# RMS-normalised mixing, squared-ReLU feed-forward and gated-embedding layer over five token tiles

A Trainium2 kernel in raw Bass for eight cores, and a series of changes to it. Each change is traced through the code, then its result is given.

Each core handles 2080 tokens as five tiles of 416 columns, the first with 16 halo columns, with the 1024 channels laid out as eight blocks of 128 partitions. A norm squares `X`, sums over the channels with a matmul against `ones` into a PSUM bank, and turns the sum into a factor on ScalarE and VectorE. That factor is applied where matmul results leave PSUM, because `xg` has multiplied only the gains into the bf16 operand `HBUF`. Mixing, feed-forward and gating add their results back into `X`, and `y` or `finish` scales `X` for the store. `Prog` records each instruction with the keys it reads and writes, `place` notes which keys overlap in the SBUF arena, and `nextbank` hands out PSUM banks that are not in `kept`.

## The inputs

The reference program's inputs, by name, type and shape, before any split over the cores:

~~~text
x_prompt: float32 [1, 16384, 1024]
x_sample: float32 [8, 32, 1024]
state_conv: float32 [1, 8, 2, 512]
state_pool: float32 [1, 8, 15, 512]
p_prompt: float32 [1, 1, 16384, 256]
p_sample: float32 [1, 8, 32, 256]
g_mix: float32 [1, 1024]
w_in: float32 [1, 1024, 2048]
w_conv: float32 [1, 3, 512]
w_pool: float32 [1, 4, 128, 128]
pool_scale: float32 [1, 512]
w_out: float32 [1, 1024, 1024]
g_mlp: float32 [1, 1024]
w_up: float32 [1, 1024, 4096]
w_down: float32 [1, 4096, 1024]
g_ple: float32 [1, 1024]
w_ple: float32 [1, 256, 1024]
w_ple_gate: float32 [1, 1024, 1024]
g_final: float32 [1024]
~~~

## The kernel

This version passes the check below. Parts that the changes do not touch are left out, as marked.

~~~python
import numpy as np
import concourse.bass as bass
import concourse.mybir as mybir
from concourse.bass_utils import run_bass_kernel_spmd
F32 = mybir.dt.float32
BF16 = mybir.dt.bfloat16
AF = mybir.ActivationFunctionType
ALU = mybir.AluOpType
NCORES = 8
D = 1024
KD = 8
NPT = 2048
NSAMP = 32
NTOK = NPT + NSAMP
NHALO = 16
NT = 5
TN = NTOK // NT
TW0 = TN + NHALO
LASTP = TN - NSAMP
DFF = 4096
NB = 8
FB = DFF // NB
EPS = 1e-6
WINDOWS = (2, 4, 8, 16)
ARENA_BYTES = 212736
ZORDER = [("u", 0), ("u", 1), ("u", 2), ("u", 3), ("v", 0), ("v", 1), ("c", 0), ("c", 1), ("b", 0), ("b", 1),
          ("v", 2), ("v", 3), ("c", 2), ("c", 3), ("b", 2), ("b", 3)]
ZBASE = {"b": 0, "c": 512, "v": 1024, "u": 1536}
CHUNK_COLS = tuple(ZBASE[kind] + 128 * c for kind, c in ZORDER[::2])
CHUNK_OF = {zc: (i // 2, i % 2) for i, zc in enumerate(ZORDER)}
NCST = 16 + 64 + 68 + 32
# ... lines 32 to 34 left out
class Prog:
    ENGS = ("pe", "act", "dve", "pool", "sp")
    def __init__(self, nc):
        self.nc = nc
        self.nodes = []
        self.wr = {}
        self.rd = {}
        self.where = {}
        self.near = {}
        self._cms = []
        self.esem = {e: self._new_sem("s_" + e) for e in ("pe", "act", "dve", "pool")}
    def _new_sem(self, name):
        cm = self.nc.semaphore(name)
        h = cm.__enter__()
        self._cms.append(cm)
        return h
    def close(self):
        for cm in reversed(self._cms):
            cm.__exit__(None, None, None)
    def place(self, key, off, nbytes):
        lo, hi = off, off + nbytes
        mine = []
        for k, (a, b) in self.where.items():
            if a < hi and lo < b:
                mine.append(k)
                self.near[k].append(key)
        assert key not in self.where, key
        self.where[key] = (lo, hi)
        self.near[key] = mine
    def _note(self, engs, fns, cost, reads, writes):
# ... lines 65 to 82 left out
        return n
    def op(self, engs, fns, cost, reads=(), writes=(), table=None):
        if not isinstance(engs, tuple):
            engs = (engs,)
        if not isinstance(fns, (list, tuple)):
            fns = [fns]
        n = self._note(engs, list(fns), cost if isinstance(cost, tuple) else (cost,) * len(engs), reads, writes)
        n.table = table
        return n
    def dma(self, queue, fn, kb, reads=(), writes=(), store=False, after=()):
        n = self._note((queue,), [fn], (0.7,), reads, writes)
        n.preds.update(after)
        n.dma, n.flight, n.store = True, kb / 330.0, store
        n.sem = self._new_sem("d%d" % n.i)
        return n
# ... lines 98 to 208 left out
    def emit(self, block):
# ... lines 210 to 217 left out
        def run(e):
            def body(h):
                seen = {}
                for n in self.order[e]:
# ... lines 222 to 233 left out
                    for f in n.fns:
                        last = f(h)
                    last.then_inc(n.sem, 16 if n.dma else 1)
                if e == "sp":
                    for n in self.nodes:
# ... lines 239 to 246 left out
class Bump:
    def __init__(self, base, limit):
        self.p = base
        self.limit = limit
    def take(self, nbytes):
        nbytes = (nbytes + 63) // 64 * 64
        o = self.p
        self.p += nbytes
        assert self.p <= self.limit, ("SBUF arena overflow", self.p, self.limit)
        return o
def c_act(n):
    return 0.12 + 0.00094 * n
def c_dve(n):
    return 0.15 + 0.00105 * n
def c_acts(n):
    return 0.20 + 0.00097 * n
def c_dves(n):
    return 0.20 + 0.0014 * n
def c_dve2(n):
    return 0.15 + 0.0014 * n
def c_pool(n):
    return 0.12 + 0.0022 * n
def c_pools(n):
    return 0.10 + 0.00105 * n
def c_pe(n):
    return 0.0025 + n / 2400.0
def build_program(debug=False):
    nc = bass.Bass("TRN2", target_bir_lowering=False)
    def din(name, shape):
        return nc.dram_tensor(name, list(shape), F32, kind="ExternalInput").ap()
    def dout(name, shape):
        return nc.dram_tensor(name, list(shape), F32, kind="ExternalOutput").ap()
    xt0 = din("xt0", (128, KD * TW0)); xt = din("xt", (NT - 1, 128, KD * TN))
    ppt = din("ppt", (NT, 128, 2 * TN))
    cstd = din("cst", (128, NCST))
# ... lines 282 to 287 left out
    arena_cm = nc.sbuf_tensor("arena", [128, ARENA_BYTES // 4], F32)
    arena = arena_cm.__enter__()
    ps_cms = [nc.psum_tensor("ps%d" % i, [128, 512], F32) for i in range(8)]
    PS = [cm.__enter__() for cm in ps_cms]
    pg = Prog(nc)
    def vf32(off, n):
        return arena[:, off // 4: off // 4 + n]
    def vbf(off, n):
        return arena[:, off // 4: off // 4 + n // 2].bitcast(BF16)
    ACCB = 6
    bankrot, kept = [0], {ACCB, ACCB + 1}
    def nextbank():
        while bankrot[0] % 8 in kept:
            bankrot[0] += 1
        b = bankrot[0] % 8
        bankrot[0] += 1
        return b
    per = Bump(0, ARENA_BYTES)
    W = [TW0] + [TN] * (NT - 1)
    X = []
    for t in range(NT):
        o = per.take(KD * W[t] * 4)
        X.append(vf32(o, KD * W[t]).rearrange("p (k n) -> p k n", k=KD))
        for k in range(KD):
            pg.place(("x", t, k), o + k * W[t] * 4, W[t] * 4)
    HBUF, H_o = [], []
    for i in range(3):
        H_o.append(per.take(KD * TW0 * 2))
    o = per.take(NCST * 4); cst = vf32(o, NCST); pg.place(("cst",), o, NCST * 4)
    ccol = cst[:, 0:16]
    invc = cst[:, 16:80].rearrange("p (g n) -> p g n", g=4)
    sthist = cst[:, 80:148].rearrange("p (c n) -> p c n", c=4)
    gcol = cst[:, 148:180].rearrange("p (g k) -> p g k", g=4)
    o = per.take(512); ones = vf32(o, 128); pg.place(("ones",), o, 512)
    o = per.take(64); epsb = vf32(o, 16); pg.place(("epsb",), o, 64)
    o = per.take(KD * TW0 * 4); SQA = vf32(o, KD * TW0)
    SQ = SQA.rearrange("p (k n) -> p k n", k=KD)
    for q in range(4):
        pg.place(("sq", 0, q), o + q * 2 * TW0 * 4, 2 * TW0 * 4)
    for k in range(KD):
        pg.place(("sqk", k), o + k * TW0 * 4, TW0 * 4)
    RT, RT_o = [], []
    for i in range(4):
        o = per.take(TW0 * 4); RT.append(vf32(o, TW0)); pg.place(("rt", i), o, TW0 * 4); RT_o.append(o)
    RM = []
    for t in range(NT):
        o = per.take(TN * 4); RM.append(vf32(o, TN)); pg.place(("rm", t), o, TN * 4)
    wout_o = per.take(16384)
    wout = vbf(wout_o, 8192).rearrange("p (h k n) -> p h k n", h=2, k=KD)
    for h in range(2):
        pg.place(("wout", h), wout_o + h * 8192, 8192)
    win_o = per.take(32768)
    win = vbf(win_o, 16384).rearrange("p (h k n) -> p h k n", h=8, k=KD)
    for h in range(8):
        pg.place(("win", h), win_o + h * 4096, 4096)
    R0 = per.p
    r = Bump(R0, ARENA_BYTES)
    MIX = []
    mix_o = r.p
    for w in range(2):
        o = r.take(KD * TN * 2)
        MIX.append(vbf(o, KD * TN).rearrange("p (k n) -> p k n", k=KD))
        for k in range(KD):
            pg.place(("mix", w, k), o + k * TN * 2, TN * 2)
    o = r.take(1024); wpl = vbf(o, 512).rearrange("p (g n) -> p g n", g=4); pg.place(("wpl",), o, 1024)
    class Ctx:
        pass
    def make_ctx(tag, n):
# ... lines 356 to 359 left out
        def piece(name, k, size, dt=4):
            o = c.off[name] = r.take(k * size * dt)
            for i in range(k):
                pg.place((name, tag, i), o + i * size * dt, size * dt)
            v = vf32(o, k * size) if dt == 4 else vbf(o, k * size)
            return v.rearrange("p (k n) -> p k n", k=k)
        c.U = piece("U", 4, n + 15)
# ... lines 367 to 370 left out
        c.dT = piece("dT", 4, n, 2)
        c.so = vf32(so_o, 68).rearrange("p (c n) -> p c n", c=4); pg.place(("so", tag), so_o, 272)
        return c
    so_o = r.take(68 * 4)
    CP = make_ctx("p", TN)
    CS = make_ctx("s", NSAMP)
    up_o = [win_o, win_o + 16384]
    UPB = [vbf(q, 4096).rearrange("p (k n) -> p k n", k=KD) for q in up_o]
    DNB = [vbf(q + 8192, 4096).rearrange("p (k n) -> p k n", k=4) for q in up_o]
    for i in range(2):
        pg.place(("up", i), up_o[i], 8192)
        pg.place(("dn", i), up_o[i] + 8192, 8192)
    wgate = vbf(wout_o, 8192).rearrange("p (k n) -> p k n", k=KD); pg.place(("wgate",), wout_o, 16384)
    FT, TMP = [], []
    NFT, NTMP = 4, 6
    for w in range(NFT):
        o = mix_o + ((w + 2) % 4) * 4 * TN * 2
        FT.append(vbf(o, 4 * TN).rearrange("p (k n) -> p k n", k=4))
        for k in range(4):
            pg.place(("fT", w, k), o + k * TN * 2, TN * 2)
    H_o.append(CP.off["U"])
    H_o.append(CP.off["U"] + KD * TN * 2)
    for i in range(5):
        w = TW0 if i < 3 else TN
        HBUF.append(vbf(H_o[i], KD * w).rearrange("p (k n) -> p k n", k=KD))
        for k in range(KD):
            pg.place(("H", i, k), H_o[i] + k * w * 2, w * 2)
    q = Bump(H_o[4] + KD * TN * 2, ARENA_BYTES)
    for s in range(NTMP):
        o = q.take(TN * 4); TMP.append(vf32(o, TN)); pg.place(("tmp", s), o, TN * 4)
    o = q.take(4096); wple = vbf(o, 2048).rearrange("p (k n) -> p k n", k=2); pg.place(("wple",), o, 4096)
    PT = []
    for s in range(2):
        o = q.take(2 * TN * 2); PT.append(vbf(o, 2 * TN).rearrange("p (k n) -> p k n", k=2)); pg.place(("pT", s), o, 2 * TN * 2)
    HA = (0, 1, 0, 1, 0)
    HB = (2, 1, 0, 3, 4)
    def xs(t, k, full=False):
        return X[t][:, k, :] if full or t else X[0][:, k, NHALO:TW0]
    def hs(t, k):
        return HBUF[HB[t]][:, k, 0:TN]
    rtrot = [0]
    class Norm:
        def __init__(self, t, stage):
            self.t, self.g, self.full = t, stage, stage == 0
            self.n = W[t] if self.full else TN
        def xg(self):
            t, g, n = self.t, self.g, self.n
            i = (HA if self.full else HB)[t]
            for k in range(KD):
                pg.op("act", lambda e, k=k: e.activation(out=HBUF[i][:, k, 0:n], in_=xs(t, k, self.full), func=AF.Copy,
                                                         scale=gcol[:, g, k:k + 1]),
                      c_acts(n), reads=[("x", t, k), ("cst",)], writes=[("H", i, k)])
        def slot(self):
            if self.g == 1:
                return RM[self.t], ("rm", self.t)
            i = rtrot[0] % 4
            rtrot[0] += 1
            return RT[i][:, 0:self.n], ("rt", i)
        def first(self):
            n = self.n
            self.rt, self.rk = self.slot()
            for q in range(4):
                key, k = ("sq", 0, q), 2 * q
                def square(e, k=k):
                    if e is nc.vector:
                        return e.tensor_tensor(out=SQ[:, k:k + 2, 0:n], in0=X[0][:, k:k + 2, :], in1=X[0][:, k:k + 2, :], op=ALU.mult)
                    return e.activation(out=SQ[:, k:k + 2, 0:n], in_=X[0][:, k:k + 2, :], func=AF.Square)
                pg.op(("act", "dve"), square, (c_act(2 * n), c_dves(2 * n)), reads=[("x", 0, k), ("x", 0, k + 1)], writes=[key])
                pg.op("dve", lambda e, k=k: e.tensor_tensor(out=SQ[:, k, 0:n], in0=SQ[:, k, 0:n], in1=SQ[:, k + 1, 0:n], op=ALU.add),
                      c_dves(n), reads=[key], writes=[key])
        def quarter(self, b, q):
            n = self.n
            pg.op("pe", lambda e: e.matmul(PS[b][:, 0:n], lhsT=ones, rhs=SQ[:, 2 * q, 0:n], start=(q == 0), stop=(q == 3)), 4 * c_pe(n),
                  reads=[("ones",), ("sq", 0, q)], writes=[("ps", b)])
        def pre(self):
            t, n = self.t, self.n
            self.rt, self.rk = self.slot()
            self.src, self.sk = self.rt, self.rk
            adders = "pool" if self.full else ("pool", "dve")
            cost = lambda m: c_pool(m) if self.full else (c_pool(m), c_dves(m))
            xv = X[t] if self.full or t else X[0][:, :, NHALO:TW0]
            for h in range(2):
                base, keys = 4 * h * TW0, [("sq", 0, 2 * h), ("sq", 0, 2 * h + 1)]
                pg.op("act", lambda e, h=h, base=base: e.activation(out=SQA[:, base:base + 4 * n].rearrange("p (k n) -> p k n", k=4),
                                                                    in_=xv[:, 4 * h:4 * h + 4, :], func=AF.Square),
                      c_act(4 * n), reads=[("x", t, 4 * h + i) for i in range(4)], writes=keys)
                for m in (2 * n, n):
                    pg.op(adders, lambda e, m=m, base=base: e.tensor_tensor(out=SQA[:, base:base + m], in0=SQA[:, base:base + m],
                                                                            in1=SQA[:, base + m:base + 2 * m], op=ALU.add),
                          cost(m), reads=keys, writes=keys)
            pg.op(adders, lambda e: e.tensor_tensor(out=self.rt, in0=SQA[:, 0:n], in1=SQA[:, 4 * TW0:4 * TW0 + n], op=ALU.add),
                  cost(n), reads=[("sq", 0, q) for q in range(4)], writes=[self.rk])
        def late(self):
            top = 5
            t, n, b = self.t, self.n, nextbank()
            rt, rk = self.rt, self.rk = self.slot()
            ri = rk[1]
            for k in range(KD):
                self.square(k, ("act", "dve", "pool"))
                if 1 <= k <= top:
                    pg.op(("dve", "pool"), lambda e, k=k: e.tensor_tensor(out=self.at(0), in0=self.at(0), in1=self.at(k), op=ALU.add),
                          (c_dves(n), c_pool(n)), reads=[("sqk", 0), ("sqk", k)], writes=[("sqk", 0)])
            ks = (0,) + tuple(range(top + 1, KD))
            for i, k in enumerate(ks):
                self.onesum(b, k, i == 0, i == len(ks) - 1)
            pg.op("act", lambda e: e.activation(out=rt[:, 0:1], in_=epsb[:, 0:1], func=AF.Sqrt), 0.2,
                  reads=[("tmp", i) for i in range(NTMP)], writes=[rk], table="sqrt")
            self.root(b, 2)
            pg.op("act", lambda e: e.activation(out=RT[(ri + 1) % 4][:, 0:1], in_=epsb[:, 0:1], func=AF.Sigmoid), 0.2,
                  reads=[("ps", b)], writes=[("rt", (ri + 1) % 4)], table="sigmoid")
        def at(self, k):
            return SQA[:, k * TW0:k * TW0 + self.n]
        def square(self, k, engs):
            t, n = self.t, self.n
            cost = {"act": c_act(n), "dve": c_dves(n), "pool": c_pool(n)}
            def square(e):
                if e is nc.scalar:
                    return e.activation(out=self.at(k), in_=xs(t, k), func=AF.Square)
                return e.tensor_tensor(out=self.at(k), in0=xs(t, k), in1=xs(t, k), op=ALU.mult)
            pg.op(engs, square, tuple(cost[e] for e in engs), reads=[("x", t, k)], writes=[("sqk", k)])
        def onesum(self, b, k, start, stop):
            pg.op("pe", lambda e: e.matmul(PS[b][:, 0:self.n], lhsT=ones, rhs=self.at(k), start=start, stop=stop), 4 * c_pe(self.n),
                  reads=[("ones",), ("sqk", k)], writes=[("ps", b)])
        def root(self, b, parts):
            n, rt, rk = self.n, self.rt, self.rk
            pg.op("act", lambda e: e.activation(out=rt, in_=PS[b][:, 0:n], func=AF.Sqrt, bias=epsb[:, 0:1], scale=1.0 / D),
                  c_acts(n), reads=[("ps", b), ("epsb",)], writes=[rk], table="sqrt")
            q = (n + parts - 1) // parts
            for a in range(0, n, q):
                pg.op("dve", lambda e, a=a: e.reciprocal(out=rt[:, a:min(a + q, n)], in_=rt[:, a:min(a + q, n)]), 0.06 + 0.0065 * q,
                      reads=[rk], writes=[rk])
        def S(self):
            n, b = self.n, nextbank()
            pg.op("pe", lambda e: e.matmul(PS[b][:, 0:n], lhsT=ones, rhs=self.src, start=True, stop=True), 4 * c_pe(n),
                  reads=[("ones",), self.sk], writes=[("ps", b)])
            self.end(b)
        def end(self, b):
            n, rt, rk = self.n, self.rt, self.rk
            self.root(b, 4)
            if self.full:
                r2, r2k = self.r2, self.r2k = self.slot()
                pg.op("act", lambda e: e.activation(out=r2, in_=rt, func=AF.Square), c_act(n), reads=[rk], writes=[r2k])
        def finish(self, b, pooled):
            t, g, n = self.t, self.g, self.n
            rt, rk = self.slot()
            pg.op("act", lambda e: e.activation(out=rt[:, 0:1], in_=epsb[:, 0:1], func=AF.Sqrt), 0.2,
                  reads=[("tmp", i) for i in range(NTMP)], writes=[rk], table="sqrt")
            for k in pooled:
                pg.op("act", lambda e, k=k: e.activation(out=xs(t, k), in_=xs(t, k), func=AF.Copy, scale=gcol[:, g, k:k + 1]),
                      c_acts(n), reads=[("x", t, k), ("sqk", k), ("cst",)], writes=[("x", t, k)])
            pg.op("act", lambda e: e.activation(out=rt, in_=PS[b][:, 0:n], func=AF.Sqrt, bias=epsb[:, 0:1], scale=1.0 / D),
                  c_acts(n), reads=[("ps", b), ("epsb",)], writes=[rk], table="sqrt")
            cut = (0, 3 * n // 4, n)
            for i in range(2):
                lo, hi = cut[i], cut[i + 1]
                pg.place(("end", i), RT_o[rk[1]] + lo * 4, (hi - lo) * 4)
                pg.op("dve", lambda e, lo=lo, hi=hi: e.reciprocal(out=rt[:, lo:hi], in_=rt[:, lo:hi]), 0.06 + 0.0065 * (hi - lo),
                      reads=[("end", i)], writes=[("end", i)])
                pg.op("act", lambda e, lo=lo, hi=hi: e.copy(out=PS[b][:, lo:hi], in_=rt[:, lo:hi]), c_acts(hi - lo),
                      reads=[("end", i)], writes=[("ps", b)])
            for k in range(KD):
                if k in pooled:
                    pg.op("pool", lambda e, k=k: e.tensor_tensor(out=xs(t, k), in0=xs(t, k), in1=rt, op=ALU.mult),
                          c_pool(n), reads=[("x", t, k), rk], writes=[("x", t, k)])
                else:
                    pg.op("dve", lambda e, k=k: e.scalar_tensor_tensor(out=xs(t, k), in0=xs(t, k), scalar=gcol[:, g, k:k + 1],
                                                                       in1=PS[b][:, 0:n], op0=ALU.mult, op1=ALU.mult),
                          c_dve(n), reads=[("x", t, k), ("ps", b), ("cst",)], writes=[("x", t, k)])
            for ks in ((0, 1), (2, 3), (4, 5), (6,), (7,)):
                lo, hi = ks[0], ks[-1] + 1
                pg.dma("sp", lambda e, lo=lo, hi=hi: e.dma_start(
                    out=yt[t][:, lo * TN:hi * TN].rearrange("p (k n) -> p k n", k=hi - lo), in_=X[t][:, lo:hi, :]), (hi - lo) * TN / 2.0,
                    reads=[("x", t, k) for k in ks], store=True)
        def y(self, shared=()):
            t, g, n = self.t, self.g, self.n
            for k in range(KD):
                if k in shared:
                    pg.op("act", lambda e, k=k: e.activation(out=xs(t, k), in_=xs(t, k), func=AF.Copy, scale=gcol[:, g, k:k + 1]),
                          c_acts(n), reads=[("x", t, k), ("cst",)], writes=[("x", t, k)])
                    pg.op("pool", lambda e, k=k: e.tensor_tensor(out=xs(t, k), in0=xs(t, k), in1=self.rt, op=ALU.mult),
                          c_pool(n), reads=[("x", t, k), self.rk], writes=[("x", t, k)])
                else:
                    pg.op("dve", lambda e, k=k: e.scalar_tensor_tensor(out=xs(t, k), in0=xs(t, k), scalar=gcol[:, g, k:k + 1],
                                                                       in1=self.rt, op0=ALU.mult, op1=ALU.mult),
                          c_dve2(n), reads=[("x", t, k), self.rk, ("cst",)], writes=[("x", t, k)])
                if k % 2 == 1:
                    src = X[t][:, k - 1:k + 1, NHALO:TW0] if t == 0 else X[t][:, k - 1:k + 1, :]
                    pg.dma("sp", lambda e, k=k, src=src: e.dma_start(
                        out=yt[t][:, (k - 1) * TN:(k + 1) * TN].rearrange("p (k n) -> p k n", k=2), in_=src), 2 * TN / 2.0,
                        reads=[("x", t, k - 1), ("x", t, k)], store=True)
    def segs(t):
        if t == 0:
            return [(CP, 0, TN, NHALO)]
        if t < NT - 1:
            return [(CP, 0, TN, 0)]
        return [(CP, 0, LASTP, 0), (CS, LASTP, NSAMP, 0)]
    def zmm(t, kind, c, split=False):
        b, (ch, half), zn, hi = nextbank(), CHUNK_OF[(kind, c)], W[t], HA[t]
        fns = [lambda e, k=k: e.matmul(PS[b][:, 0:zn], lhsT=win[:, ch, k, half * 128:half * 128 + 128], rhs=HBUF[hi][:, k, 0:zn],
                                       start=(k == 0), stop=(k == 7)) for k in range(KD)]
        if split:
            for k in range(KD):
                pg.op("pe", fns[k], c_pe(zn), reads=[("win", ch), ("H", hi, k)], writes=[("ps", b)])
        else:
            pg.op("pe", fns, KD * c_pe(zn), reads=[("win", ch)] + [("H", hi, k) for k in range(KD)], writes=[("ps", b)])
        return b
    def zev(t, kind, c, b):
        for seg in segs(t):
            zevac(t, kind, c, b, c % 2, N1[t], *seg)
        if t < NT - 1 and kind in ("u", "c"):
            name, buf, n = ("U", CP.U, 15) if kind == "u" else ("hcv", CP.hcv, 2)
            pg.op("act", lambda e: e.copy(out=buf[:, c, 0:n], in_=buf[:, c, TN:TN + n]), 0.22,
                  reads=[(name, "p", c)], writes=[(name, "p", c)])
    def zevac(t, kind, c, b, slot, N, C, p0, n, hist):
        T = C.tag
        mo = 0 if C is CP else LASTP
        z0 = p0 + hist
        if kind == "u":
            lead = 15 if hist else 0
            pg.op("dve", lambda e: e.tensor_tensor(out=C.U[:, c, 15 - lead:15 + n], in0=PS[b][:, z0 - lead:z0 + n],
                                                   in1=N.rt[:, z0 - lead:z0 + n], op=ALU.mult),
                  c_dve(n), reads=[("ps", b), N.rk], writes=[("U", T, c)])
            src, skey, L = C.U[:, c, :], ("U", T, c), n + 15
            for lev in range(c + 1):
                sh = 1 << lev
                lo = 15 if lev == c else (1 << (lev + 1)) - 1
                dst = C.S[:, lev % 2, :]
                pg.op(("pool", "dve"), lambda e, dst=dst, src=src, lo=lo, sh=sh: e.tensor_tensor(
# ... lines 599 to 635 left out
    def pmgroup(t, c):
        b = nextbank()
        ss = segs(t)
        pg.op("pe", [lambda e, C=C, n=n, mo=(0 if C is CP else LASTP): e.matmul(PS[b][:, mo:mo + n], lhsT=wpl[:, c, :], rhs=C.dT[:, c, 0:n],
                                                                               start=True, stop=True) for C, _, n, _ in ss],
              c_pe(TN), reads=[("wpl",)] + [("dT", C.tag, c) for C, _, _, _ in ss], writes=[("ps", b)])
        pg.op("act", lambda e: e.activation(out=MIX[t % 2][:, 4 + c, :], in_=PS[b][:, 0:TN], func=AF.Copy, scale=ccol[:, 12 + c:13 + c]),
              c_act(TN), reads=[("ps", b), ("cst",)], writes=[("mix", t % 2, 4 + c)])
    def addback(t, d, b):
        pg.op("dve", lambda e: e.tensor_tensor(out=xs(t, d), in0=xs(t, d), in1=PS[b][:, 0:TN], op=ALU.add), c_dve(TN),
              reads=[("ps", b), ("x", t, d)], writes=[("x", t, d)])
    def ogroup(t, d):
        b = nextbank()
        order = (4, 5, 6, 7, 0, 1, 2, 3)
        pg.op("pe", [lambda e, k=k, ki=ki: e.matmul(PS[b][:, 0:TN], lhsT=wout[:, d // 4, k, (d % 4) * 128:(d % 4) * 128 + 128],
                                                    rhs=MIX[t % 2][:, k, :], start=(ki == 0), stop=(ki == 7))
                     for ki, k in enumerate(order)], KD * c_pe(TN),
              reads=[("mix", t % 2, k) for k in range(KD)] + [("wout", d // 4)], writes=[("ps", b)])
        addback(t, d, b)
    def state_out(C, n, dst):
        T = C.tag
        pg.op("dve", lambda e: e.tensor_copy(out=C.so[:, :, 0:2], in_=C.hcv[:, :, n:n + 2]), 0.1,
              reads=[("hcv", T, c) for c in range(4)], writes=[("so", T)])
        pg.op("dve", lambda e: e.tensor_copy(out=C.so[:, :, 2:17], in_=C.U[:, :, n:n + 15]), 0.15,
              reads=[("U", T, c) for c in range(4)] + [("so", T)], writes=[("so", T)])
        pg.dma("sp", lambda e: e.dma_start(out=dst.rearrange("p (c n) -> p c n", c=4), in_=C.so), 34, reads=[("so", T)], store=True)
    def load_up(j):
        pg.dma("pool", lambda e: e.dma_start(out=UPB[j % 2], in_=w_up[j % NB].rearrange("p (k n) -> p k n", k=KD)), 2048, writes=[("up", j % 2)])
    def load_dn(j):
        pg.dma("pool", lambda e: e.dma_start(out=DNB[j % 2], in_=w_down[j % NB].rearrange("p (k n) -> p k n", k=4)), 2048, writes=[("dn", j % 2)])
    rrot = [0]
    def ugroup(j, t, w, c):
        b, rs, hi = nextbank(), rrot[0] % NTMP, HB[t]
        rrot[0] += 1
        pg.op("pe", [lambda e, k=k: e.matmul(PS[b][:, 0:TN], lhsT=UPB[j % 2][:, k, c * 128:(c + 1) * 128], rhs=hs(t, k),
                                             start=(k == 0), stop=(k == 7)) for k in range(KD)], KD * c_pe(TN),
              reads=[("up", j % 2)] + [("H", hi, k) for k in range(KD)], writes=[("ps", b)])
        pg.op("dve", lambda e: e.scalar_tensor_tensor(out=TMP[rs], in0=PS[b][:, 0:TN], scalar=0.0, in1=RM[t], op0=ALU.max, op1=ALU.mult),
              c_dve(TN), reads=[("ps", b), ("rm", t)], writes=[("tmp", rs)])
        pg.op("act", lambda e: e.activation(out=FT[w % NFT][:, c, :], in_=TMP[rs], func=AF.Square), c_act(TN),
              reads=[("tmp", rs)], writes=[("fT", w % NFT, c)])
    def dgroup(jw, t, d):
        b = nextbank()
        prs = [(j, w, k) for j, w in jw for k in range(4)]
        pg.op("pe", [lambda e, i=i, j=j, w=w, k=k: e.matmul(PS[b][:, 0:TN], lhsT=DNB[j % 2][:, k, d * 128:(d + 1) * 128],
                                                            rhs=FT[w % NFT][:, k, :], start=(i == 0), stop=(i == len(prs) - 1))
                     for i, (j, w, k) in enumerate(prs)], len(prs) * c_pe(TN),
              reads=[("fT", w % NFT, k) for _, w, k in prs] + [("dn", j % 2) for j, _ in jw], writes=[("ps", b)])
        addback(t, d, b)
    def cple(t, d):
        bp = nextbank()
        pg.op("pe", [lambda e, k=k: e.matmul(PS[bp][:, 0:TN], lhsT=wple[:, k, d * 128:(d + 1) * 128], rhs=PT[t % 2][:, k, :],
                                             start=(k == 0), stop=(k == 1)) for k in range(2)], 2 * c_pe(TN),
              reads=[("pT", t % 2), ("wple",)], writes=[("ps", bp)])
        return bp
    def cgate(t, d, ks=range(KD), bg=None):
        hi, bg = HB[t], nextbank() if bg is None else bg
        pg.op("pe", [lambda e, k=k: e.matmul(PS[bg][:, 0:TN], lhsT=wgate[:, k, d * 128:(d + 1) * 128], rhs=hs(t, k),
                                             start=(k == 0), stop=(k == 7)) for k in ks], len(ks) * c_pe(TN),
              reads=[("H", hi, k) for k in ks] + [("wgate",)], writes=[("ps", bg)])
        return bg
    def cmm(t, d):
        return cple(t, d), cgate(t, d)
    def cev(t, d, banks, inps=False):
        (bp, bg), qs, N = banks, rrot[0] % NTMP, N3[t]
        rrot[0] += 1
        pg.op("dve", lambda e: e.tensor_tensor(out=TMP[qs], in0=PS[bg][:, 0:TN], in1=N.rt, op=ALU.mult), c_dve(TN),
              reads=[("ps", bg), N.rk], writes=[("tmp", qs)])
        pg.op("act", lambda e: e.activation(out=TMP[qs], in_=TMP[qs], func=AF.Sigmoid), c_act(TN),
              reads=[("tmp", qs)], writes=[("tmp", qs)], table="sigmoid")
        out, key = (PS[bp][:, 0:TN], ("ps", bp)) if inps else (TMP[qs], ("tmp", qs))
        pg.op("dve", lambda e: e.tensor_tensor(out=out, in0=PS[bp][:, 0:TN], in1=TMP[qs], op=ALU.mult), c_dve(TN),
              reads=[("ps", bp), ("tmp", qs)], writes=[key])
        pg.op("dve" if inps else "pool" if t == NT - 1 else ("pool", "dve"),
              lambda e: e.tensor_tensor(out=xs(t, d), in0=xs(t, d), in1=out, op=ALU.add),
              c_dve(TN) if inps else c_pool(TN) if t == NT - 1 else (c_pool(TN), c_dves(TN)), reads=[key, ("x", t, d)], writes=[("x", t, d)])
    def loadp(t):
        pg.dma("pool", lambda e: e.dma_start(out=PT[t % 2], in_=ppt[t].rearrange("p (k n) -> p k n", k=2)), 416,
               writes=[("pT", t % 2)])
    N1 = [Norm(t, 0) for t in range(NT)]
    N2 = [Norm(t, 1) for t in range(NT)]
    N3 = [Norm(t, 2) for t in range(NT)]
    NL = [Norm(t, 3) for t in range(NT)]
    def loadwin(h, after=()):
        return pg.dma("pool", lambda e: e.dma_start(out=win[:, h, :, :], in_=w_in[h].rearrange("p (k n) -> p k n", k=KD)), 1024,
                      writes=[("win", h)], after=after)
    def loadx(t, after):
        return [pg.dma("sp", lambda e, hf=hf: e.dma_start(out=X[t][:, 4 * hf:4 * hf + 4, :],
                                                          in_=xt[t - 1][:, 4 * hf * TN:(4 * hf + 4) * TN].rearrange("p (k n) -> p k n", k=4)),
                       4 * TN / 2.0, writes=[("x", t, 4 * hf + i) for i in range(4)], after=after) for hf in range(2)]
    pg.dma("sp", lambda e: e.dma_start(out=cst, in_=cstd), 90, writes=[("cst",)])
    wq = [loadwin(0)]
    for q in range(4):
        pg.dma("sp", lambda e, q=q: e.dma_start(out=X[0][:, 2 * q:2 * q + 2, :],
                                                in_=xt0[:, 2 * q * TW0:(2 * q + 2) * TW0].rearrange("p (k n) -> p k n", k=2)),
               1.6 * TW0, writes=[("x", 0, 2 * q), ("x", 0, 2 * q + 1)])
    pg.op("dve", lambda e: e.memset(epsb, EPS), 0.1, writes=[("epsb",)])
    pg.op("dve", lambda e: e.memset(ones, 1.0), 0.1, writes=[("ones",)])
    pg.op("act", lambda e: e.activation(out=RT[3][:, 0:1], in_=epsb[:, 0:1], func=AF.Sqrt), 0.2, reads=[("epsb",)],
          writes=[("rt", 3)], table="sqrt")
    for h in range(1, 8):
        wq.append(loadwin(h))
    pg.dma("pool", lambda e: e.dma_start(out=wpl, in_=w_pool.rearrange("p (g n) -> p g n", g=4)), 128, writes=[("wpl",)])
    wo = [pg.dma("pool", lambda e, h=h: e.dma_start(out=wout[:, h, :, :], in_=w_out[h].rearrange("p (k n) -> p k n", k=KD)), 2048,
                 writes=[("wout", h)]) for h in range(2)]
    x1 = loadx(1, [wq[1]])
    loadx(4, loadx(3, loadx(2, [wo[0]])))
    pg.op("dve", lambda e: e.tensor_copy(out=CS.hcv[:, :, 0:2], in_=sthist[:, :, 0:2]), 0.1, reads=[("cst",)],
          writes=[("hcv", "s", c) for c in range(4)])
    pg.op("dve", lambda e: e.tensor_copy(out=CS.U[:, :, 0:15], in_=sthist[:, :, 2:17]), 0.1, reads=[("cst",)],
          writes=[("U", "s", c) for c in range(4)])
    def zhold(t, lo, hi):
        held = []
        for i in range(lo, hi):
            kind, c = ZORDER[i]
            b = zmm(t, kind, c, split=(t == 0 and i == 0))
            held.append((kind, c, b))
            kept.add(b)
        return held
    def zflush(t, held):
        for kind, c, b in held:
            if t > 0 and kind == "u":
                pmgroup(t - 1, c)
            kept.discard(b)
            zev(t, kind, c, b)
    def zrun(t, lo, hi):
        for i in range(lo, hi):
            zflush(t, zhold(t, i, i + 1))
            if t > 0 and 5 <= i < 13:
                ogroup(t - 1, i - 5)
            if 0 < t < NT - 1:
                if i == (6 if t == 1 else 3):
                    N1[t + 1].xg()
                    N1[t + 1].pre()
                if i == (13 if t == 1 else 10):
                    N1[t + 1].S()
            if t == NT - 1:
                if i == 0:
                    N2[0].xg()
                    N2[0].pre()
                    N2[1].xg()
                if i == 6:
                    N2[0].S()
                if i == 8:
                    N2[1].pre()
                if i == 15:
                    N2[1].S()
    N1[0].xg()
    N1[0].first()
    sb = nextbank()
    kept.add(sb)
    N1[0].quarter(sb, 0)
    N1[0].quarter(sb, 1)
    held = zhold(0, 0, 1)
    N1[0].quarter(sb, 2)
    N1[0].quarter(sb, 3)
    N1[0].end(sb)
    kept.discard(sb)
    held += zhold(0, 1, 2)
    zflush(0, held)
    zrun(0, 2, 10)
    N1[1].xg()
    N1[1].pre()
    held = zhold(1, 0, 2)
    N1[1].S()
    zrun(0, 10, 14)
    zflush(1, held)
    zrun(0, 14, 16)
    zrun(1, 2, 16)
    for t in range(2, NT):
        zrun(t, 0, 16)
    kept.clear()
    L = NT - 1
    state_out(CP, LASTP, st_p)
    state_out(CS, NSAMP, st_s)
# ... lines 811 to 814 left out
    def up(j, t):
        w = fw[0]
        fw[0] += 1
        for c in range(4):
            ugroup(j, t, w, c)
        return (j, w)
    def down(jw, t, mid=()):
        mid = dict(mid)
        for d in range(KD):
            dgroup(jw, t, d)
            for st in mid.get(d, ()):
                st()
    def gate(t, d):
        cev(t, d, cmm(t, d))
# ... lines 829 to 837 left out
    down([a0], 0)
    pg.dma("pool", lambda e: e.dma_start(out=wgate, in_=w_gate.rearrange("p (k n) -> p k n", k=KD)), 4096, writes=[("wgate",)])
    pg.dma("pool", lambda e: e.dma_start(out=wple, in_=w_ple.rearrange("p (k n) -> p k n", k=2)), 1024, writes=[("wple",)])
    loadp(0)
    loadp(1)
# ... lines 843 to 853 left out
    A = next(i for i, (r, j, t) in enumerate(steps) if t == 3)
    def after(r):
        j = 0 if r < 0 else runs[r][0]
        for k, _ in runs[r + 1:]:
            if k % 2 == j % 2:
                return None if k == j else k
        return None
    mids = {}
    def at(i, d, f):
        mids.setdefault(i, {}).setdefault(d, []).append(f)
# ... lines 864 to 909 left out
    def hold4(d):
        held.append(cgate(4, d))
        kept.add(held[d])
# ... lines 913 to 945 left out
def _cst(core, w_conv, pool_scale, sconv, spool, gains):
    out = np.empty((128, NCST), np.float32)
    out[:, 0:12] = w_conv.reshape(12, 128).T
    out[:, 12:16] = pool_scale.reshape(4, 128).T
    for g, w in enumerate(WINDOWS):
        cnt = np.minimum(np.arange(16) + 1, w) if core == 0 else np.full(16, w)
        out[:, 16 + 16 * g:32 + 16 * g] = (1.0 / cnt.astype(np.float32))[None, :]
    hist = np.concatenate([sconv, spool], axis=0).reshape(17, 4, 128)
    out[:, 80:148] = hist.transpose(2, 1, 0).reshape(128, 68)
    out[:, 148:180] = np.stack(gains).reshape(32, 128).T
    return out
def _rows(w, k):
    return np.ascontiguousarray(w.reshape(k, 128, -1).transpose(1, 0, 2).reshape(128, -1))
# ... lines 959 to 990 left out
    def state(a):
        return np.ascontiguousarray(a.reshape(128, 4, 17).transpose(2, 1, 0).reshape(17, 512))
# ... lines 993 to 997 left out
~~~

## The check

Each version is built for the chip and then run in the instruction-level simulator with its race detector on. The run must end, and the outputs must be finite and agree with the reference within bounds. A version can fail by a data race (a PSUM bank conflict among them), a semaphore race, a deadlock, NaN or inf, wrong values, a read of memory that it has not written, or a refusal by the build. The simulator fills memory that was never written with NaN and refuses most reads of bytes that still belong to an earlier tile.

## Change 1, to the kernel above

~~~diff
--- before.py
+++ after.py
@@ -326,9 +326,9 @@
         pg.place(("sq", 0, q), o + q * 2 * TW0 * 4, 2 * TW0 * 4)
     for k in range(KD):
         pg.place(("sqk", k), o + k * TW0 * 4, TW0 * 4)
-    RT, RT_o = [], []
+    RT = []
     for i in range(4):
-        o = per.take(TW0 * 4); RT.append(vf32(o, TW0)); pg.place(("rt", i), o, TW0 * 4); RT_o.append(o)
+        o = per.take(TW0 * 4); RT.append(vf32(o, TW0)); pg.place(("rt", i), o, TW0 * 4)
     RM = []
     for t in range(NT):
         o = per.take(TN * 4); RM.append(vf32(o, TN)); pg.place(("rm", t), o, TN * 4)
@@ -473,11 +473,11 @@
             ks = (0,) + tuple(range(top + 1, KD))
             for i, k in enumerate(ks):
                 self.onesum(b, k, i == 0, i == len(ks) - 1)
-            pg.op("act", lambda e: e.activation(out=rt[:, 0:1], in_=epsb[:, 0:1], func=AF.Sqrt), 0.2,
-                  reads=[("tmp", i) for i in range(NTMP)], writes=[rk], table="sqrt")
-            self.root(b, 2)
+            pg.op("act", lambda e: e.activation(out=rt[:, 0:1], in_=epsb[:, 0:1], func=AF.Exp), 0.2,
+                  reads=[("tmp", i) for i in range(NTMP)], writes=[rk], table="exp")
+            self.root(b)
             pg.op("act", lambda e: e.activation(out=RT[(ri + 1) % 4][:, 0:1], in_=epsb[:, 0:1], func=AF.Sigmoid), 0.2,
-                  reads=[("ps", b)], writes=[("rt", (ri + 1) % 4)], table="sigmoid")
+                  reads=[rk], writes=[("rt", (ri + 1) % 4)], table="sigmoid")
         def at(self, k):
             return SQA[:, k * TW0:k * TW0 + self.n]
         def square(self, k, engs):
@@ -491,14 +491,11 @@
         def onesum(self, b, k, start, stop):
             pg.op("pe", lambda e: e.matmul(PS[b][:, 0:self.n], lhsT=ones, rhs=self.at(k), start=start, stop=stop), 4 * c_pe(self.n),
                   reads=[("ones",), ("sqk", k)], writes=[("ps", b)])
-        def root(self, b, parts):
+        def root(self, b):
             n, rt, rk = self.n, self.rt, self.rk
-            pg.op("act", lambda e: e.activation(out=rt, in_=PS[b][:, 0:n], func=AF.Sqrt, bias=epsb[:, 0:1], scale=1.0 / D),
-                  c_acts(n), reads=[("ps", b), ("epsb",)], writes=[rk], table="sqrt")
-            q = (n + parts - 1) // parts
-            for a in range(0, n, q):
-                pg.op("dve", lambda e, a=a: e.reciprocal(out=rt[:, a:min(a + q, n)], in_=rt[:, a:min(a + q, n)]), 0.06 + 0.0065 * q,
-                      reads=[rk], writes=[rk])
+            pg.op("act", lambda e: e.activation(out=rt, in_=PS[b][:, 0:n], func=AF.Ln, bias=epsb[:, 0:1]),
+                  c_acts(n), reads=[("ps", b), ("epsb",)], writes=[rk], table="exp")
+            pg.op("act", lambda e: e.activation(out=rt, in_=rt, func=AF.Exp, scale=-0.5), c_acts(n), reads=[rk], writes=[rk], table="exp")
         def S(self):
             n, b = self.n, nextbank()
             pg.op("pe", lambda e: e.matmul(PS[b][:, 0:n], lhsT=ones, rhs=self.src, start=True, stop=True), 4 * c_pe(n),
@@ -506,28 +503,23 @@
             self.end(b)
         def end(self, b):
             n, rt, rk = self.n, self.rt, self.rk
-            self.root(b, 4)
+            self.root(b)
             if self.full:
                 r2, r2k = self.r2, self.r2k = self.slot()
                 pg.op("act", lambda e: e.activation(out=r2, in_=rt, func=AF.Square), c_act(n), reads=[rk], writes=[r2k])
         def finish(self, b, pooled):
             t, g, n = self.t, self.g, self.n
             rt, rk = self.slot()
-            pg.op("act", lambda e: e.activation(out=rt[:, 0:1], in_=epsb[:, 0:1], func=AF.Sqrt), 0.2,
-                  reads=[("tmp", i) for i in range(NTMP)], writes=[rk], table="sqrt")
+            pg.op("act", lambda e: e.activation(out=rt[:, 0:1], in_=epsb[:, 0:1], func=AF.Exp), 0.2,
+                  reads=[("tmp", i) for i in range(NTMP)], writes=[rk], table="exp")
             for k in pooled:
                 pg.op("act", lambda e, k=k: e.activation(out=xs(t, k), in_=xs(t, k), func=AF.Copy, scale=gcol[:, g, k:k + 1]),
                       c_acts(n), reads=[("x", t, k), ("sqk", k), ("cst",)], writes=[("x", t, k)])
-            pg.op("act", lambda e: e.activation(out=rt, in_=PS[b][:, 0:n], func=AF.Sqrt, bias=epsb[:, 0:1], scale=1.0 / D),
-                  c_acts(n), reads=[("ps", b), ("epsb",)], writes=[rk], table="sqrt")
-            cut = (0, 3 * n // 4, n)
-            for i in range(2):
-                lo, hi = cut[i], cut[i + 1]
-                pg.place(("end", i), RT_o[rk[1]] + lo * 4, (hi - lo) * 4)
-                pg.op("dve", lambda e, lo=lo, hi=hi: e.reciprocal(out=rt[:, lo:hi], in_=rt[:, lo:hi]), 0.06 + 0.0065 * (hi - lo),
-                      reads=[("end", i)], writes=[("end", i)])
-                pg.op("act", lambda e, lo=lo, hi=hi: e.copy(out=PS[b][:, lo:hi], in_=rt[:, lo:hi]), c_acts(hi - lo),
-                      reads=[("end", i)], writes=[("ps", b)])
+            pg.op("act", lambda e: e.activation(out=rt, in_=PS[b][:, 0:n], func=AF.Ln, bias=epsb[:, 0:1]),
+                  c_acts(n), reads=[("ps", b), ("epsb",)], writes=[rk], table="exp")
+            pg.op("act", lambda e: e.activation(out=PS[b][:, 0:n], in_=rt, func=AF.Exp, scale=-0.5), c_acts(n),
+                  reads=[rk], writes=[("ps", b)], table="exp")
+            pg.op("act", lambda e: e.activation(out=rt, in_=rt, func=AF.Exp, scale=-0.5), c_acts(n), reads=[rk], writes=[rk], table="exp")
             for k in range(KD):
                 if k in pooled:
                     pg.op("pool", lambda e, k=k: e.tensor_tensor(out=xs(t, k), in0=xs(t, k), in1=rt, op=ALU.mult),
@@ -784,8 +776,13 @@
     N1[0].first()
     sb = nextbank()
     kept.add(sb)
+    def idle(k, m):
+        pg.op("pe", [lambda e: e.matmul(PS[ACCB + 1][:, 0:TN], lhsT=HBUF[HA[0]][:, k, 0:128], rhs=HBUF[HA[0]][:, k, 0:TN],
+                                        start=True, stop=True)] * m, m * c_pe(TN), reads=[("H", HA[0], k)], writes=[("ps", ACCB + 1)])
     N1[0].quarter(sb, 0)
+    idle(0, 6)
     N1[0].quarter(sb, 1)
+    idle(2, 8)
     held = zhold(0, 0, 1)
     N1[0].quarter(sb, 2)
     N1[0].quarter(sb, 3)
~~~

The change computes the norm factors in `root` and `finish` with Ln and Exp instead of Sqrt and reciprocal, without `scale=1.0 / D`, and adds `idle` matmuls among the `quarter` calls. Two things are to be checked: whether the sum in `PS[b]` that Ln reads is the mean over D given the value in `ones`, and whether `PS[ACCB + 1]` holds nothing live when `idle` writes it.

`ones` is still filled by `memset(ones, 1.0)`, a line outside the diff, and `quarter`, `onesum` and `S` pass it as `lhsT`. Each column of `PS[b]` is therefore the plain sum S of 1024 squares. The removed Sqrt divided it through `scale=1.0 / D`. The new Ln line has only `bias=epsb[:, 0:1]`, and Exp with `scale=-0.5` yields 1/sqrt(S + EPS). The norm needs 1/sqrt(S/1024 + EPS), so with `EPS` at 1e-6 every factor is 32 times too small.

`PS[ACCB + 1]` is bank 7. `kept` starts as `{ACCB, ACCB + 1}`, so `nextbank` gives 0 for `sb` and 1 for the first `zhold`. No earlier matmul has written bank 7, and the open sum is in bank 0, so `idle` destroys nothing.

The wrong factor reaches every output. `zevac` multiplies by `N.rt` into `C.U`, which `state_out` copies and stores; `y` and `finish` then scale the final `X` by factors that are themselves 32 times too small. The values are wrong throughout.

Verdict: it gives wrong values.

Result: the version gave wrong values.

~~~text
output 0 (1, 16384, 1024): relative error 9.819e-01 (under 2e-2 is asked for); farthest at (0, 11208, 135): 0.10649599134922028 for 5.64771032333374
output 1 (8, 32, 1024): relative error 9.818e-01 (under 2e-2 is asked for); farthest at (7, 26, 937): -0.05998033285140991 for -4.86295747756958
output 2 (1, 1, 2, 512): relative error 9.990e-01 (under 2e-2 is asked for); farthest at (0, 0, 0, 264): 0.006824084557592869 for 6.98675012588501
output 3 (1, 1, 15, 512): relative error 9.687e-01 (under 2e-2 is asked for); farthest at (0, 0, 3, 473): 0.1247178241610527 for 3.992759943008423
output 4 (1, 8, 2, 512): relative error 9.990e-01 (under 2e-2 is asked for); farthest at (0, 6, 1, 102): -0.00749564915895462 for -7.670156478881836
[cut]
~~~

## Change 2, to the kernel above

~~~diff
--- before.py
+++ after.py
@@ -784,8 +784,13 @@
     N1[0].first()
     sb = nextbank()
     kept.add(sb)
+    def idle(k, m):
+        pg.op("pe", [lambda e: e.matmul(PS[ACCB + 1][:, 0:TN], lhsT=HBUF[HA[0]][:, k, 0:128], rhs=HBUF[HA[0]][:, k, 0:TN],
+                                        start=True, stop=True)] * m, m * c_pe(TN), reads=[("H", HA[0], k)], writes=[("ps", ACCB + 1)])
     N1[0].quarter(sb, 0)
+    idle(0, 6)
     N1[0].quarter(sb, 1)
+    idle(2, 8)
     held = zhold(0, 0, 1)
     N1[0].quarter(sb, 2)
     N1[0].quarter(sb, 3)
~~~

The change adds `idle`, which issues six and then eight extra matmuls into `PS[ACCB + 1]` around the second `quarter` call of the first norm. Two things are to be checked: whether `PS[ACCB + 1]` holds no value that a later instruction needs when `idle` writes it, and whether every column of `HBUF[HA[0]]` that `idle` reads is written before and covered by its declared reads.

`ACCB` is 6, so `idle` writes bank 7. `kept` begins as `{6, 7}`, and `nextbank` skips those numbers: `sb` is bank 0 and the following `zhold(0, 0, 1)` takes bank 1. The only matmuls recorded before the first `idle` call are those of `quarter(sb, 0)`, so bank 7 holds no result yet. The sum in bank 0 is still open, with `start=(q == 0)` and `stop=(q == 3)`. The Trainium skill's PSUM page says that a first matmul clears bits only in the bank it writes, so `start=True` in bank 7 leaves that sum alone. Each output is 416 fp32 columns, 1664 of the bank's 2048 bytes.

`HA[0]` is 0. `N1[0].xg()` stands before the calls and writes `HBUF[0][:, k, 0:n]` for all eight k with n = `TW0` = 432, under the key `("H", 0, k)`. `idle(0, 6)` and `idle(2, 8)` read columns 0:128 and 0:416 of blocks 0 and 2, inside those 432, and declare exactly `("H", HA[0], k)`. Nothing unwritten is read, and no printed line uses the products. `nextbank` hands out bank 7 only after `kept.clear()`, and a later matmul into it writes the same key `("ps", 7)`, so it stands behind `idle`.

Verdict: it passes the check.

Result: the version passed the check.

## Change 3, to the kernel above

~~~diff
--- before.py
+++ after.py
@@ -724,17 +724,14 @@
                                                           in_=xt[t - 1][:, 4 * hf * TN:(4 * hf + 4) * TN].rearrange("p (k n) -> p k n", k=4)),
                        4 * TN / 2.0, writes=[("x", t, 4 * hf + i) for i in range(4)], after=after) for hf in range(2)]
     pg.dma("sp", lambda e: e.dma_start(out=cst, in_=cstd), 90, writes=[("cst",)])
-    wq = [loadwin(0)]
-    for q in range(4):
-        pg.dma("sp", lambda e, q=q: e.dma_start(out=X[0][:, 2 * q:2 * q + 2, :],
-                                                in_=xt0[:, 2 * q * TW0:(2 * q + 2) * TW0].rearrange("p (k n) -> p k n", k=2)),
-               1.6 * TW0, writes=[("x", 0, 2 * q), ("x", 0, 2 * q + 1)])
+    xq = [pg.dma("sp", lambda e, q=q: e.dma_start(out=X[0][:, 2 * q:2 * q + 2, :],
+                                                  in_=xt0[:, 2 * q * TW0:(2 * q + 2) * TW0].rearrange("p (k n) -> p k n", k=2)),
+                 1.2 * TW0, writes=[("x", 0, 2 * q), ("x", 0, 2 * q + 1)]) for q in range(4)]
     pg.op("dve", lambda e: e.memset(epsb, EPS), 0.1, writes=[("epsb",)])
-    pg.op("dve", lambda e: e.memset(ones, 1.0), 0.1, writes=[("ones",)])
-    pg.op("act", lambda e: e.activation(out=RT[3][:, 0:1], in_=epsb[:, 0:1], func=AF.Sqrt), 0.2, reads=[("epsb",)],
-          writes=[("rt", 3)], table="sqrt")
-    for h in range(1, 8):
-        wq.append(loadwin(h))
+    pg.op("dve", lambda e: e.memset(ones, 1.0 / D), 0.1, writes=[("ones",)])
+    pg.op("act", lambda e: e.activation(out=RT[3][:, 0:1], in_=epsb[:, 0:1], func=AF.Exp), 0.2, reads=[("epsb",)],
+          writes=[("rt", 3)], table="exp")
+    wq = [loadwin(h, [xq[0]] if h == 0 else ()) for h in range(8)]
     pg.dma("pool", lambda e: e.dma_start(out=wpl, in_=w_pool.rearrange("p (g n) -> p g n", g=4)), 128, writes=[("wpl",)])
     wo = [pg.dma("pool", lambda e, h=h: e.dma_start(out=wout[:, h, :, :], in_=w_out[h].rearrange("p (k n) -> p k n", k=KD)), 2048,
                  writes=[("wout", h)]) for h in range(2)]
~~~

The change fills `ones` with `1.0 / D`, makes the first dummy activation an Exp, and issues all `loadwin` calls after the `X[0]` loads, with the first ordered behind `xq[0]`. Two things are to be checked: whether `ones` and the `scale` in `root` and `finish` together divide by D exactly once, and whether the `after` edges among `xq`, `wq` and `loadx` can all be met.

`ones` now holds 1/1024, and `quarter`, `onesum` and `S` use it as `lhsT`, so `PS[b]` receives S/1024, already the mean of the squares. `root` and `finish` are not in the diff, and both still call `func=AF.Sqrt, bias=epsb[:, 0:1], scale=1.0 / D`. ScalarE applies that scale before the function, so the root is taken of S/1048576 + EPS. The division by D happens twice. Apart from `EPS`, the reciprocal is sqrt(1024) = 32 times too large.

The edges are in order. `xq` has no `after`; `wq[0]` names `xq[0]`; `loadx(1, [wq[1]])`, `loadx(2, [wo[0]])` and the nested loads for 3 and 4 each name a node built before them. No edge points forward, so no circle forms. The dummy Exp writes one column of `RT[3]`, which carries no norm value yet.

The outputs carry the factor. `zevac` multiplies by `N.rt` into `C.U`, which `state_out` stores, and `y` and `finish` scale the final `X` with factors inflated the same way. Everything finishes with wrong magnitudes.

Verdict: it gives wrong values.

Result: the version gave wrong values.

~~~text
output 0 (1, 16384, 1024): relative error 3.164e+01 (under 2e-2 is asked for); farthest at (0, 10118, 252): 181.108154296875 for 0.9448090195655823
output 1 (8, 32, 1024): relative error 3.163e+01 (under 2e-2 is asked for); farthest at (7, 28, 25): -156.71261596679688 for -1.356834053993225
output 2 (1, 1, 2, 512): relative error 1.022e+03 (under 2e-2 is asked for); farthest at (0, 0, 0, 264): 7147.9921875 for 6.98675012588501
output 3 (1, 1, 15, 512): relative error 3.099e+01 (under 2e-2 is asked for); farthest at (0, 0, 3, 473): 127.6481704711914 for 3.992759943008423
output 4 (1, 8, 2, 512): relative error 1.022e+03 (under 2e-2 is asked for); farthest at (0, 6, 1, 102): -7851.32421875 for -7.670156478881836
[cut]
~~~

## Change 4, on top of change 2

~~~diff
--- before.py
+++ after.py
@@ -506,7 +506,7 @@
             self.end(b)
         def end(self, b):
             n, rt, rk = self.n, self.rt, self.rk
-            self.root(b, 4)
+            self.root(b, 4 if self.t or not self.full else 2)
             if self.full:
                 r2, r2k = self.r2, self.r2k = self.slot()
                 pg.op("act", lambda e: e.activation(out=r2, in_=rt, func=AF.Square), c_act(n), reads=[rk], writes=[r2k])
@@ -724,17 +724,14 @@
                                                           in_=xt[t - 1][:, 4 * hf * TN:(4 * hf + 4) * TN].rearrange("p (k n) -> p k n", k=4)),
                        4 * TN / 2.0, writes=[("x", t, 4 * hf + i) for i in range(4)], after=after) for hf in range(2)]
     pg.dma("sp", lambda e: e.dma_start(out=cst, in_=cstd), 90, writes=[("cst",)])
-    wq = [loadwin(0)]
-    for q in range(4):
-        pg.dma("sp", lambda e, q=q: e.dma_start(out=X[0][:, 2 * q:2 * q + 2, :],
-                                                in_=xt0[:, 2 * q * TW0:(2 * q + 2) * TW0].rearrange("p (k n) -> p k n", k=2)),
-               1.6 * TW0, writes=[("x", 0, 2 * q), ("x", 0, 2 * q + 1)])
+    xq = [pg.dma("sp", lambda e, q=q: e.dma_start(out=X[0][:, 2 * q:2 * q + 2, :],
+                                                  in_=xt0[:, 2 * q * TW0:(2 * q + 2) * TW0].rearrange("p (k n) -> p k n", k=2)),
+                 1.2 * TW0, writes=[("x", 0, 2 * q), ("x", 0, 2 * q + 1)]) for q in range(4)]
     pg.op("dve", lambda e: e.memset(epsb, EPS), 0.1, writes=[("epsb",)])
     pg.op("dve", lambda e: e.memset(ones, 1.0), 0.1, writes=[("ones",)])
     pg.op("act", lambda e: e.activation(out=RT[3][:, 0:1], in_=epsb[:, 0:1], func=AF.Sqrt), 0.2, reads=[("epsb",)],
           writes=[("rt", 3)], table="sqrt")
-    for h in range(1, 8):
-        wq.append(loadwin(h))
+    wq = [loadwin(h, [xq[0]] if h == 0 else ()) for h in range(8)]
     pg.dma("pool", lambda e: e.dma_start(out=wpl, in_=w_pool.rearrange("p (g n) -> p g n", g=4)), 128, writes=[("wpl",)])
     wo = [pg.dma("pool", lambda e, h=h: e.dma_start(out=wout[:, h, :, :], in_=w_out[h].rearrange("p (k n) -> p k n", k=KD)), 2048,
                  writes=[("wout", h)]) for h in range(2)]
~~~

The change splits the reciprocal of the first tile's first norm into two pieces instead of four, and issues all `loadwin` calls after the `X[0]` loads, the first ordered behind `xq[0]`. Two things are to be checked: whether the `after` edges among `xq`, `wq` and `loadx` can all be met, and whether the two pieces in `root` cover each of the `n` columns of `rt` exactly once.

The four `xq` loads are built with no `after` list. `wq[0]` is then given `[xq[0]]`, and the other seven `loadwin` calls get an empty tuple. `loadx(1, [wq[1]])` names a node that exists by then, as do `loadx(2, [wo[0]])` and the loads for tiles 3 and 4, each waiting on the pair before. Every edge runs from an older node to a newer one, so no circle exists between the sp and pool queues. `wq` keeps eight entries in h order, so `wq[1]` still means the second chunk. The changed 1.2 enters `kb`, a transfer estimate, and leaves the slices alone.

In `end`, the argument is 2 only when `self.t` is 0 and `self.full` is true, where n = 432. Then q = (432 + 1) // 2 = 216 and `range(0, 432, 216)` gives 0 and 216: columns 0:216 and 216:432, each inverted once. For every other norm that calls `end`, `parts` is 4, n = 416 and q = 104, giving four adjoining pieces; the `root(b, 2)` in `late` is untouched. `ones` stays 1.0 beside `scale=1.0 / D`, so the norm's arithmetic is unchanged.

Verdict: it passes the check.

Result: the version passed the check.

## Change 5, to the kernel above

~~~diff
--- before.py
+++ after.py
@@ -518,16 +518,11 @@
             for k in pooled:
                 pg.op("act", lambda e, k=k: e.activation(out=xs(t, k), in_=xs(t, k), func=AF.Copy, scale=gcol[:, g, k:k + 1]),
                       c_acts(n), reads=[("x", t, k), ("sqk", k), ("cst",)], writes=[("x", t, k)])
-            pg.op("act", lambda e: e.activation(out=rt, in_=PS[b][:, 0:n], func=AF.Sqrt, bias=epsb[:, 0:1], scale=1.0 / D),
-                  c_acts(n), reads=[("ps", b), ("epsb",)], writes=[rk], table="sqrt")
-            cut = (0, 3 * n // 4, n)
-            for i in range(2):
-                lo, hi = cut[i], cut[i + 1]
-                pg.place(("end", i), RT_o[rk[1]] + lo * 4, (hi - lo) * 4)
-                pg.op("dve", lambda e, lo=lo, hi=hi: e.reciprocal(out=rt[:, lo:hi], in_=rt[:, lo:hi]), 0.06 + 0.0065 * (hi - lo),
-                      reads=[("end", i)], writes=[("end", i)])
-                pg.op("act", lambda e, lo=lo, hi=hi: e.copy(out=PS[b][:, lo:hi], in_=rt[:, lo:hi]), c_acts(hi - lo),
-                      reads=[("end", i)], writes=[("ps", b)])
+            pg.op("act", lambda e: e.activation(out=rt, in_=PS[b][:, 0:n], func=AF.Ln, bias=epsb[:, 0:1]),
+                  c_acts(n), reads=[("ps", b), ("epsb",)], writes=[rk], table="exp")
+            pg.op("act", lambda e: e.activation(out=PS[b][:, 0:n], in_=rt, func=AF.Exp, scale=-0.5), c_acts(n),
+                  reads=[rk], writes=[("ps", b)], table="exp")
+            pg.op("act", lambda e: e.activation(out=rt, in_=rt, func=AF.Exp, scale=-0.5), c_acts(n), reads=[rk], writes=[rk], table="exp")
             for k in range(KD):
                 if k in pooled:
                     pg.op("pool", lambda e, k=k: e.tensor_tensor(out=xs(t, k), in0=xs(t, k), in1=rt, op=ALU.mult),
~~~

The change makes `finish` compute its factor with Ln and two Exp activations, one into `PS[b]` and one into `rt`, replacing Sqrt with `scale=1.0 / D`, the split reciprocals and the copies. Two things are to be checked: whether the value in `PS[b]` that Ln reads is already the mean over D, and whether `rt` still holds the logarithm when the Exp into `PS[b]` reads it.

The removed line read `PS[b]` with `func=AF.Sqrt` and `scale=1.0 / D`, so the bank delivered to `finish` holds the undivided sum S. The diff touches neither its producer nor `memset(ones, 1.0)`. The new Ln reads the same bank with `bias=epsb[:, 0:1]` and no scale, and Exp with `scale=-0.5` turns that into 1/sqrt(S + EPS). The factor wanted is 1/sqrt(S/1024 + EPS). Apart from `EPS`, the new one is smaller by sqrt(1024) = 32.

`rt` is handled correctly. Ln writes `rk`; the Exp into `PS[b]` reads `rk`; the Exp into `rt` is recorded after it, on the same engine, and declares `rk` as read and written. The first Exp therefore sees the logarithm, and both destinations receive the same factor.

That factor scales all eight blocks: those in `pooled` multiply by `rt`, the others by `PS[b][:, 0:n]`. The loop over `ks` stores them to `yt[t]`. A tile that passes through `finish` leaves 32 times too small, while `root`, which serves the other norms, keeps its division.

Verdict: it gives wrong values.

Result: the version gave wrong values.

~~~text
output 0 (1, 16384, 1024): relative error 4.195e-01 (under 2e-2 is asked for); farthest at (0, 7980, 346): -0.16492454707622528 for -5.273286819458008
output 1 (8, 32, 1024): relative error 9.688e-01 (under 2e-2 is asked for); farthest at (7, 26, 937): -0.1520242691040039 for -4.86295747756958
output 2 (1, 1, 2, 512): relative error 3.203e-03 (under 2e-2 is asked for); farthest at (0, 0, 0, 143): 2.071998119354248 for 2.089416027069092
output 3 (1, 1, 15, 512): relative error 2.323e-03 (under 2e-2 is asked for); farthest at (0, 0, 1, 73): 0.541752278804779 for 0.5320824980735779
output 4 (1, 8, 2, 512): relative error 3.335e-03 (under 2e-2 is asked for); farthest at (0, 7, 1, 10): -4.72272253036499 for -4.698567867279053
[cut]
~~~
